# A change to a kernel

A Trainium2 kernel in raw Bass. Each change is traced through the code before it is run; then its result is given, and at the end why.

## The inputs

From the reference program:

~~~python
D_MODEL = 1024
BATCH = 1
SEQ = 512
DEPTH = 1
MIX_DIM = D_MODEL
RWKV_HEADS = 8
RWKV_HEAD_DIM = 64
RWKV_DIM = RWKV_HEADS * RWKV_HEAD_DIM
LORA_W = 64
LORA_A = 64
LORA_G = 128
DIFF_HEADS = 4
DIFF_HEAD_DIM = 64
DIFF_DIM = DIFF_HEADS * 2 * DIFF_HEAD_DIM
RWKV_COLS = 3 * RWKV_DIM + LORA_W + LORA_A + LORA_G
DIFF_COLS = 3 * DIFF_DIM
IN_COLS = RWKV_COLS + DIFF_COLS
Q_BLOCK = 128
D_FF = 2816
CONV_WIDTH = 3
DECAY_SCALE = math.exp(-0.5)
RWKV_LN_EPS = 64e-5
NORM_EPS = 1e-6
SUBLN_EPS = 1e-5
NEG_INF = -1e30
D_CONV = D_MODEL // 2
D_POOL = D_MODEL // 2
D_SC = D_MODEL // 2
CONV_A_K = 31
SC_K = 3
POOL_WINDOWS = (2, 4, 8, 16)
N_POOL_GROUPS = len(POOL_WINDOWS)
POOL_GROUP_DIM = D_POOL // N_POOL_GROUPS
POOL_OUT_DIM = D_MODEL // N_POOL_GROUPS
MAX_WINDOW = max(POOL_WINDOWS)
N_BRANCH = 3
PROJ_SPLITS = (D_CONV, 2 * D_CONV, 2 * D_CONV + D_POOL, 2 * D_CONV + D_POOL + D_SC,
               2 * D_CONV + D_POOL + 2 * D_SC, 2 * D_CONV + D_POOL + 3 * D_SC)
def setup_inputs(seed=0):
    out = dict(first_inputs(seed))
    for name, value in second_inputs(seed + 1).items():
        if name != "x":
            out[name + "_2"] = value
    return out
def setup_inputs(seed=0):
    import zlib
    import numpy as np
    out = dict(_drawn_inputs(seed))
    spreads = {}
    factors = {'k_k': 6.963,
     'ln_x_b': 4.177,
     'lambda_q1': 5.401,
     'conv_b': 2.723,
     'norm_mix_g_2': 3.634,
     'conv_a_b_2': 21.926,
     'ln_a_g_2': 34.076,
     'ln_a_b_2': 30.727,
     'pool_scale_2': 7.391,
     'norm_x_g_2': 8.0,
     'norm_mem_g_2': 8.0,
     'norm_ffn_g_2': 4.288,
     'b_rg_2': 29.867,
     'b_re_2': 49.485,
     'norm_f_g_2': 7.901}
    for name, (base, spread) in spreads.items():
        noise = np.random.default_rng([zlib.crc32(name.encode()), seed]).standard_normal(out[name].shape)
        drawn = base * np.exp(spread * noise) if base else spread * noise
        out[name] = __import__('jax').numpy.asarray(drawn.astype(out[name].dtype))
    for name, factor in factors.items():
        out[name] = (out[name] * factor).astype(out[name].dtype)
    return out
~~~

## The kernel

This version passes the check below. Parts that the changes do not touch are left out, as marked.

~~~python
import math
from contextlib import ExitStack
import concourse.bass as bass
from concourse import mybir
F32 = mybir.dt.float32
F32R = mybir.dt.float32r
ALU = mybir.AluOpType
ACT = mybir.ActivationFunctionType
AX = mybir.AxisListType
P = 128
D = 1024
S = 512
KT = D // P
TT = S // P
HD = 64
NCH = S // HD
# ... lines 17 to 19 left out
DECAY_SCALE = math.exp(-0.5)
LAM_INIT = 0.8 - 0.6 * math.exp(-0.3 * 0)
# ... lines 22 to 49 left out
PCOLS = [("ln_attn_pre", 8), ("mu", 14), ("w_decay0", 4), ("w_iclr0", 4), ("k_k", 4), ("k_a", 4), ("r_k", 4),
# ... lines 51 to 54 left out
CCOLS = [("ident", P), ("ones", P), ("blk", P), ("eps", 8), ("alibi", S), ("mask_nr", 2 * HD), ("mask_lv", LEVELS * HD),
         ("reset", S), ("spare", S), ("id64", HD), ("invcnt", 4 * POOL_PAD), ("rank", 4),
# ... lines 57 to 68 stand in the diff
        out[name] = (at, w)
        at += w
# ... lines 71 to 73 left out
def build(nc, xT, memT, wstream, params, consts, lora, poolw, normf, out):
    with ExitStack() as ctx:
# ... lines 76 to 79 left out
        def at(name, shape, offset, dt=F32):
# ... lines 81 to 98 left out
        sml = sb("sml", [64])
        rs, sd = sml[:, 0:4], sml[:, 4:8]
        lam_d, lam_e, lam_n, g08 = sml[:, 8:10], sml[:, 10:12], sml[:, 12:13], sml[:, 13:14]
        kn = sml[:, 32:40].rearrange("p (t h) -> p t h", h=2)
        vn = sml[:, 40:48].rearrange("p (t h) -> p t h", h=2)
        hn = sml[:, 48:52]
        mx = sml[:, 16:20]
        nmx = sml[:, 20:24]
        den = sml[:, 24:28]
        rden = sml[:, 28:32]
# ... lines 109 to 115 left out
        K = at("K", [4, S], ar + 8 * KB)
# ... lines 117 to 121 left out
        QT = at("QT", [4, S], ar + 40 * KB)
        KD = at("KD", [4, S], xt_off)
        DV = at("DV", [TT, S], xt_off + 8 * KB)
        SC = at("SC", [2, 2, S], ar + 48 * KB)
        SQO = sq
        ring = top_of["raw"] + 16 * KB
        AT = at("AT", [TT, S], ring + 40 * KB)
        Wt = [at("Wr", [8, S], top_of["raw"]), at("Wx", [8, S], x_off)]
        AR = at("AR", [TT, 2, P], x_off + 16 * KB)
        BT = at("BT", [S], x_off + 20 * KB)
        KH = at("KH", [S], x_off + 22 * KB)
# ... lines 133 to 145 left out
        GTt = [at(f"GT{i}", [NCH, HD], wo[i] + 10 * KB) for i in range(2)]
        STt = [at(f"ST{i}", [NCH, HD], wo[i] + 8 * KB) for i in range(2)]
        HSt = [at(f"HS{i}", [NCH, HD], wo[i] + 14 * KB) for i in range(2)]
# ... lines 149 to 216 left out
        mb = ctx.enter_context(nc.psum_tensor("mb", [P, 4, S], F32))
        def cs(name, a=0, b=None):
            o, w = CO[name]
            return cst[:, o + a:o + (w if b is None else b)]
# ... lines 221 to 223 left out
        ident, ones, blk = cs("ident"), cs("ones"), cs("blk")
# ... lines 225 to 229 left out
        acc_ready, evac, ev_used = sem("acc_ready"), sem("evac"), sem("ev_used")
# ... lines 231 to 234 left out
        names = ("lam_dot lora_act at_sc at_mx at_e at_p at_t at_te at_o at_sq at_ss at_sd at_done rk_up rk_upg "
                 "rk_sig rk_g rk_kk rk_cum rk_ksq rk_kss rk_kmx rk_ksd rk_exp rk_hat rk_bsum rk_bonus rk_tok "
# ... lines 237 to 244 left out
        def in_beats(main, side, pairs=4):
            for ct in range(pairs):
                for beat in BEATS:
                    if beat in main:
                        main[beat](ct)
                    for name in SIDE.get(beat, ()):
# ... lines 251 to 271 left out
            return (mb if hh else acc)[:, x if hh else 2 + x, :]
        def turn_bank(hh):
# ... lines 274 to 279 stand in the diff
            first = CO["alibi"][0]
            sp.dma_start(par[:, :], params).then_inc(in_par, 16)
# ... lines 282 to 362 left out
        def _(pe):
            mm = nc.tensor.matmul
            def mm3(out_, a, b, start, stop):
                mm(out_, a[0], b[0], start=start, stop=False)
                mm(out_, a[0], b[1], start=False, stop=False)
                return mm(out_, a[1], b[0], start=False, stop=stop)
# ... lines 369 to 397 left out
            def norm_sums(r, nt=TT):
                pe.wait_ge(sq_used, KT * (r + 1))
                for t in range(nt):
                    last = mm(mb[:, 0, t:t + 1], sqa[:, t * P:(t + 1) * P], ones[:, 0:1], start=True, stop=True)
                last.then_inc(st_sum, 1)
            def norm_spread(r, nt=TT):
                pe.wait_ge(rs_ready, NARROW[r])
                for t in range(nt):
                    last = mm(mb[:, 1, t * P:(t + 1) * P], rs[:, t:t + 1].to_broadcast([P, P]), ident,
# ... lines 407 to 411 left out
            def raw_blocks(name, r):
                for b in range(2):
                    n, t = B0[name] + b, T0[name] + 2 * b
                    begin_block(n, t)
                    for k in range(KT):
# ... lines 417 to 423 left out
                        if b == 0 and r in SUMMED:
                            pe.wait_ge(sq_ready, KT * r + k + 1)
                            mm(mb[:, 0, :], ones, sq[:, k % 2, :], start=(k == 0),
                               stop=(k == KT - 1)).then_inc(sq_used, 1)
                        elif b == 0 and k == KT - 1:
                            pe.wait_ge(sq_used, KT * (r + 1))
                            mm(mb[:, 0, :], ones, sqa[:, :], start=True, stop=True).then_inc(st_sum, 1)
            def pair_sums(dst, src):
                for t in range(TT):
                    last = mm(dst[:, 2 * t:2 * t + 2], src[:, t * P:(t + 1) * P],
                              blk.rearrange("p (h c) -> p h c", h=2)[:, :, 0], start=True, stop=True)
                return last
            def pair_spread(dst, src):
                for t in range(TT):
                    for hh in range(2):
                        last = mm(dst[HD * hh:HD * hh + HD, t * P:(t + 1) * P],
                                  src[:, t, hh:hh + 1].to_broadcast([P, HD]), ident, start=True, stop=True)
                return last
            def keys(ct):
                if ct < 4:
                    pe.wait_ge(s["rk_ksq"], ct + 1)
                    pair_sums(mb[:, 1, 8:16], Wt[ct % 2][:, 5, :]).then_inc(s["rk_kss"], 1)
# ... lines 446 to 457 left out
            def scores(u):
                h, i = divmod(u, TT)
# ... lines 460 to 477 stand in the diff
                for j in range(TT):
                    last = mm(mb[:, 3, j * P:S], DV[:, j, h * P:(h + 1) * P], AT[:, j, j * P:S],
                              start=(j == 0), stop=(j == TT - 1))
                last.then_inc(s["at_o"], 1)
            def head_sums(h):
                pe.wait_ge(s["at_sq"], h + 1)
                for t in range(TT):
                    last = mm(mb[:, 2, t:t + 1], SQO[:, 0, t * P:(t + 1) * P], ones[:, 0:1], start=True, stop=True)
                last.then_inc(s["at_ss"], 1)
            def head_spread(h):
                pe.wait_ge(s["at_rr"], h + 1)
                for t in range(TT):
                    last = mm(mb[:, 2, t * P:(t + 1) * P], hn[:, t:t + 1].to_broadcast([P, P]), ident,
                              start=True, stop=True)
                last.then_inc(s["at_sp"], 1)
            def up(ct):
# ... lines 494 to 503 left out
                mm(bank(0, 1), lor[0:64, 0, c], LO[0:64, :], start=True, stop=True)
                mm(bank(1, 1), lor[64:128, 0, c], LO[64:128, :], start=True, stop=True).then_inc(s["rk_up"], 1)
            def up_gate(ct):
                if ct < 4:
                    pe.wait_ge(s["rk_sig"], ct + 1)
                    mm(bank(0, 1), lor[:, 1, ct * P:(ct + 1) * P], GLO[:, :], start=True,
# ... lines 510 to 513 left out
            def turned_in(ct, i, a):
                if i:
                    pe.wait_ge(s["rk_toke"], 4 * ct + i)
                for t in range(TT):
                    last = nc.tensor.transpose(acc[:, 3, t * P:(t + 1) * P], a(t), ident)
                last.then_inc(s["rk_tok"], 1)
            def bonus(ct):
                pe.wait_ge(s["rk_toke"], 4 * ct + 4)
                mm(acc[:, 3, :], blk, Wt[ct % 2][:, 3, :], start=True, stop=True).then_inc(s["rk_bsum"], 1)
            def products(hh, x, left):
                ps = hp(hh)
                for t in range(TT):
                    for c in range(2):
                        o = t * P + HD * c
                        last = mm(bank(hh, x)[hp(c), t * P:(t + 1) * P].rearrange("p (a j) -> p a j", a=2),
# ... lines 529 to 535 stand in the diff
                    ps = hp(hh)
                    for t in range(TT):
                        for c in range(2):
                            o = t * P + HD * c
                            last = mm(turn_bank(hh)[hp(c), t * HD:(t + 1) * HD], AR[ps, t, 0, hp(c)],
# ... lines 541 to 544 left out
            def ak(ct):
                if ct:
# ... lines 547 to 552 stand in the diff
                    products(hh, 1, KH).then_inc(s["rk_ak"], 1)
            def by_halves(out_, left, right):
                for t in range(TT):
                    for c in range(2):
                        last = mm(out_[hp(c), t * HD:(t + 1) * HD], left(hp(c), t), right(hp(c), t),
                                  start=True, stop=True)
                return last
            def turn_t(hh):
                by_halves(turn_bank(hh), lambda p, t: Tm[p, hh, t, :],
                          lambda p, t: ident[p, p]).then_inc(s["rk_tt"], 1)
            def level(l):
                def run(ct):
                    for hh in range(2):
                        pe.wait_ge(s["rk_tm"], 6 * ct * 2 + 2 * (l - 1) + hh + 1)
# ... lines 567 to 572 stand in the diff
                        by_halves(bank(hh, 0), lambda p, t: TTm[p, hh, t, :],
                                  lambda p, t: Qm[p, hh, t, :]).then_inc(s["rk_t"], 1)
# ... lines 575 to 582 left out
                        turned_in(ct, 1, lambda t: V[:, ct, t * P:(t + 1) * P])
                    elif l == 3:
# ... lines 585 to 591 stand in the diff
                    else:
                        bonus(ct)
# ... lines 594 to 603 left out
            def wu(ct):
                for hh in range(2):
                    pe.wait_ge(s["rk_tte"], 12 * ct + 10 + hh + 1)
                    pe.wait_ge(s["rk_xe"], 2 * ct + hh + 1)
                    for t in range(TT):
                        for c in range(2):
                            last = mm(bank(hh, 0)[hp(c), t * P:(t + 1) * P], TTm[hp(c), hh, t, :],
                                      AXb[hp(c), t, hh].rearrange("p a b -> p (a b)"), start=True, stop=True)
                    last.then_inc(s["rk_wu"], 1)
            def gh(ct):
                for hh in range(2):
                    ps = hp(hh)
                    pe.wait_ge(s["rk_wue"], 2 * ct + hh + 1)
                    for c in range(NCH):
                        t, cp = c // 2, hp(c % 2)
                        g, h = slice(t * HD, (t + 1) * HD), slice(256 + t * HD, 256 + (t + 1) * HD)
                        mm(acc[ps, c % 2, g], WU[cp, hh, t, 0:HD], Btok[cp, t, ps], start=True, stop=True)
# ... lines 621 to 626 stand in the diff
                        for hh in range(2):
                            last = mm(bank(c, 1)[hp(hh), t * HD:(t + 1) * HD], WU[hp(c), hh, t, 0:HD],
                                      NR[hp(c), hh, t, 1, :], start=True, stop=True)
                    last.then_inc(s["rk_z"], 1)
            def y1(ct):
                for t in range(TT):
                    for c in range(2):
                        for hh in range(2):
                            o = acc[hp(hh), c, t * HD:(t + 1) * HD]
                            mm(o, WU[hp(c), hh, t, HD:P], NR[hp(c), hh, t, 1, :], start=True, stop=False)
                            last = mm(o, Vtok[hp(c), t, hp(hh)], AKRK[hp(c), hh, t, 1, :], start=False,
                                      stop=True)
                last.then_inc(s["rk_y1"], 1)
            def enter(c):
                def run(ct):
# ... lines 642 to 644 left out
                    for hh in range(2):
                        ps = slice(HD * hh, HD * hh + HD)
                        last = mm(mb[ps, 0, 0:HD], GTt[ct % 2][ps, c - 1, :], STt[ct % 2][ps, c - 1, :],
# ... lines 648 to 658 left out
            def y(ct):
# ... lines 660 to 663 left out
                for c in range(1, NCH):
                    for hh in range(2):
                        last = mm(acc[hp(hh), y_bank(ct), c * HD:(c + 1) * HD], STt[ct % 2][hp(hh), c, :],
# ... lines 667 to 671 left out
            def mu(ct):
                pe.wait_ge(s["rk_ys"], ct + 1)
                mm(mean_bank(ct), blk, Wt[ct % 2][:, 0, :], start=True, stop=True).then_inc(s["rk_mu"], 1)
                if ct == 3:
                    out_first((1,))
            def var(ct):
                pe.wait_ge(s["rk_dsq"], ct + 1)
                pair_sums(var_bank(ct), Wt[ct % 2][:, 2, :]).then_inc(s["rk_var"], 1)
                if ct == 3:
                    out_first((2,))
            up(0)
            up_gate(0)
            def last_mu(ct):
                if ct == 3:
                    mu(ct)
# ... lines 687 to 690 left out
            main = {"nr": nr, "ak": ak, "wu": wu, "gh": gh, "y1": y1, "y": y, "mu": last_mu, "var": last_var}
            main |= {f"l{l}": level(l) for l in range(1, LEVELS)} | {f"s{c}": enter(c) for c in range(2, NCH)}
            in_beats(main, {"scores": scores, "turn": turn, "head_out": head_out, "head_sums": head_sums,
                            "up": up, "up_gate": up_gate})
# ... lines 695 to 728 left out
            def pooled(m):
# ... lines 730 to 733 left out
                mm(mb[:, 2 + m % 2, :], pw[:, m // 2, (m % 2) * P:(m % 2 + 1) * P], PL[:, m // 2, :],
# ... lines 735 to 751 left out
            for b in range(4):
                n, t = B0["gate"] + 10 + b, T0["gate"] + 24 + 2 * b
                block_tiles(n, t, n % RING, t % 4)
                if b == 0:
                    pe.wait_ge(s["la_in"], 1)
                    mm(mb[:, 0, :], ones, sqa[:, :], start=True, stop=True).then_inc(s["la_mu"], 1)
                elif b == 1:
                    pe.wait_ge(s["la_sum"], 4)
                    for x in range(TT):
                        last = mm(mb[:, 1, x:x + 1], sqa[:, x * P:(x + 1) * P], ones[:, 0:1], start=True,
                                  stop=True)
                    last.then_inc(s["la_var"], 1)
                elif b == 2:
                    pe.wait_ge(s["la_rr"], 1)
                    for y in range(TT):
                        last = mm(mb[:, 1, y * P:(y + 1) * P], hn[:, y:y + 1].to_broadcast([P, P]), ident,
# ... lines 768 to 784 left out
            def x_scores(u):
# ... lines 786 to 789 left out
                for k in range(2):
                    last = mm(x_bank(u), QX[:, 2 * h + k, i * P:(i + 1) * P], KX[:, 2 * h + k, :],
                              start=(k == 0), stop=(k == 1))
                last.then_inc(s["xs_sc"], 1)
            def x_turn(u):
# ... lines 795 to 797 left out
                for j in range(2):
                    last = nc.tensor.transpose(mb[:, 2 + u % 2, j * P:(j + 1) * P], PX[:, u % 2, j * P:(j + 1) * P],
                                               ident)
                last.then_inc(s["xs_t"], 1)
            def x_out(h):
# ... lines 803 to 805 left out
                for v in range(2):
                    for j in range(2):
                        last = mm(acc[:, v, :], VX[:, j, h * 256 + v * P:h * 256 + (v + 1) * P], PTx[:, j, :],
# ... lines 809 to 831 left out
            for t in range(TT):
                last = nc.tensor.transpose(acc[:, t, 0:P], LGT[:, t * P:(t + 1) * P], ident)
            last.then_inc(s["rt_lg"], 1)
            def spread_gate(i, e):
# ... lines 836 to 839 left out
                for t in range(TT):
                    last = mm(mb[:, 2 + e % 2, t * P:(t + 1) * P], gcur[:, t, e:e + 1].to_broadcast([P, P]), ident,
# ... lines 842 to 865 left out
            def turn_rows(q):
                t, half = q // 2, q % 2
                for k in range(4):
                    last = nc.tensor.transpose(acc[:, 2 + q % 2, k * P:(k + 1) * P],
                                               XT[:, 4 * half + k, t * P:(t + 1) * P], ident)
                last.then_inc(s["f_tok"], 1)
            def gathered(i, first=False, last_group=False):
# ... lines 873 to 875 left out
                def turn_hidden(b):
# ... lines 877 to 881 left out
                    nc.tensor.transpose(mb[:, 2 + b % 2, 0:P], tmp[:, b % 2, P:2 * P], ident).then_inc(s["f_ht"], 1)
# ... lines 883 to 928 left out
            for q in range(8):
# ... lines 930 to 933 left out
                for k in range(4):
                    last = nc.tensor.transpose(mb[:, 2 + q % 2, k * P:(k + 1) * P],
                                               XTG[:, 4 * half + k, t * P:(t + 1) * P], ident)
                last.then_inc(s["f_tok"], 1)
            pe.wait_ge(s["f_mask"], 1)
            for t in range(TT + 1):
                for j in range(min(t + 1, TT)):
                    last = mm(mb[:, 0, t * 16:(t + 1) * 16], (uptor if j == t else onesr)[:, :],
# ... lines 942 to 966 left out
        def _(act):
            actv = nc.scalar.activation
            chain_n = [0]
            def link(ins):
                chain_n[0] += 1
                ins.then_inc(achain, 1)
                act.wait_ge(achain, chain_n[0])
# ... lines 974 to 1016 left out
            def norm_root(r, nt=TT, preload=True):
                if preload:
                    actv(sml[:, 60:61], cs("eps", 0, 1), ACT.Sqrt)
                if r in WIDE:
# ... lines 1021 to 1024 left out
                    actv(sqa[:, :], mb[:, 0, :], ACT.Sqrt, bias=cs("eps", 0, 1), scale=1.0 / D).then_inc(sd_ready, 1)
                    return
                else:
                    act.wait_ge(st_sum, OTHERS[r])
                    sums = mb[:, 0, 0:nt]
                actv(sd[:, 0:nt], sums, ACT.Sqrt, bias=cs("eps", 0, 1), scale=1.0 / D).then_inc(sd_ready, 1)
# ... lines 1031 to 1050 left out
            for b in range(13):
                if 0 < b < 10:
                    ahead(B0["in"] + b)
                if b == 10:
# ... lines 1055 to 1058 left out
                    actv(lam_e, lam_d, ACT.Exp).then_inc(s["lora_act"], 1)
                    act.wait_ge(s["rk_kk"], 1)
                    actv(Wt[0][:, 5, :], Wt[0][:, 4, :], ACT.Square).then_inc(s["rk_ksq"], 1)
                elif b == 11:
                    act.wait_ge(s["rk_kss"], 1)
                    actv(kn, mb[:, 1, 8:16].rearrange("p (t h) -> p t h", h=2), ACT.Sqrt).then_inc(s["rk_ksd"], 1)
                    actv(sml[:, 60:61], cs("eps", 0, 1), ACT.Exp)
                for t in (2 * b, 2 * b + 1):
# ... lines 1067 to 1069 left out
                    elif t < 18:
                        direct(t, QT[:, t - 14, :], acc[:, t % 4, :], 0.125)
# ... lines 1072 to 1077 left out
            def exp(u):
                w = (u % TT + 1) * P
                act.wait_ge(s["at_mx"], u + 1)
                for c in range(2):
                    x = 2 * (u % 2) + c
                    last = actv(SC[:, u % 2, c, 0:w], SC[:, u % 2, c, 0:w], ACT.Exp, bias=nmx[:, x:x + 1],
                                accum_out=den[:, x:x + 1])
# ... lines 1085 to 1094 stand in the diff
                actv(SQO[:, 0, :], mb[:, 3, :], ACT.Square).then_inc(s["at_sq"], 1)
            def head_root(h):
                act.wait_ge(s["at_ss"], h + 1)
                actv(hn, mb[:, 2, 0:TT], ACT.Sqrt, bias=cs("eps", 1, 2), scale=1.0 / P).then_inc(s["at_sd"], 1)
            def gbuf(ct):
                return ev[:, ct % 2, 2:S + 2]
            def up(ct):
                if ct < 4:
                    W = Wt[ct % 2]
# ... lines 1104 to 1106 left out
            def up_gate(ct):
                if ct < 4:
                    W = Wt[ct % 2]
                    act.wait_ge(s["rk_upg"], ct + 1)
                    actv(gbuf(ct), bank(0, 1), ACT.Copy).then_inc(s["rk_g"], 1)
            def key_square(ct):
                if ct < 4:
                    W = Wt[ct % 2]
                    act.wait_ge(s["rk_kk"], ct + 1)
                    actv(W[:, 5, :], W[:, 4, :], ACT.Square).then_inc(s["rk_ksq"], 1)
            def exps(ct):
                if ct < 4:
                    W = Wt[ct % 2]
                    act.wait_ge(s["rk_cum"], ct + 1)
                    actv(W[:, 6, :], W[:, 2, :], ACT.Exp)
                    actv(W[:, 7, :], W[:, 2, :], ACT.Exp, scale=-1.0)
                    actv(W[:, 3, :], W[:, 3, :], ACT.Exp).then_inc(s["rk_exp"], 1)
                    actv(sml[:, 60:61], cs("eps", 0, 1), ACT.Sqrt)
# ... lines 1125 to 1140 left out
            def turned_t(l):
                def run(ct):
# ... lines 1143 to 1145 left out
                    if l == 1:
                        if ct < 3:
                            act.wait_ge(s["rk_kss"], ct + 2)
# ... lines 1149 to 1165 stand in the diff
                    act.wait_ge(s["rk_wu"], 2 * ct + hh + 1)
                    actv(flat(WU[:, hh]), bank(hh, 0), ACT.Copy).then_inc(s["rk_wue"], 1)
            def gh(ct):
# ... lines 1169 to 1171 left out
            def mu(ct):
                W = Wt[ct % 2]
                act.wait_ge(s["rk_d"], ct + 1)
                actv(W[:, 2, :], W[:, 1, :], ACT.Square).then_inc(s["rk_dsq"], 1)
            def var(ct):
                act.wait_ge(s["rk_var"], ct + 1)
                actv(vn, var_bank(ct)[:, 0:2 * TT].rearrange("p (t h) -> p t h", h=2), ACT.Sqrt, bias=cs("eps", 2, 3),
                     scale=1.0 / HD).then_inc(s["rk_sd"], 1)
            def affine(ct):
                W = Wt[ct % 2]
                act.wait_ge(s["rk_vs"], 2 * ct + 2)
                actv(W[:, 1, :], W[:, 1, :], ACT.Identity, bias=pr("ln_x_b", ct),
                     scale=pr("ln_x_w", ct)).then_inc(s["rk_sd"], 1)
            def before_mu(ct):
                key_square(ct + 1)
                if ct:
                    mu(ct - 1)
            def last_mu(ct):
                if ct == 3:
                    mu(ct)
# ... lines 1192 to 1194 left out
            up(0)
            up_gate(0)
            exps(0)
            main = {"ak": before_mu, "wu": wu, "gh": gh, "mu": last_mu, "var": last_var}
            main |= {f"l{l}": turned_t(l) for l in range(1, LEVELS)}
            in_beats(main, {"exp": exp, "turned": turned, "head_square": head_square, "head_root": head_root,
                            "up": up, "up_gate": up_gate, "exps": exps})
# ... lines 1202 to 1282 left out
            for b in range(4):
# ... lines 1284 to 1294 left out
                elif b == 1:
                    actv(sml[:, 60:61], cs("eps", 0, 1), ACT.Sqrt)
                    act.wait_ge(s["la_var"], 1)
                    actv(hn, mb[:, 1, 0:TT], ACT.Sqrt, bias=cs("eps", 0, 1),
# ... lines 1299 to 1339 left out
            def x_exp(u):
                act.wait_ge(s["xs_mx"], u + 1)
                actv(EXx[:, u % 2, :], x_bank(u), ACT.Exp, bias=nmx[:, u % 4:u % 4 + 1],
# ... lines 1343 to 1375 left out
            actv(sml[:, 60:61], cs("eps", 0, 1), ACT.Sqrt)
# ... lines 1377 to 1386 left out
            def gathered(i, first=False, last=False):
# ... lines 1388 to 1415 left out
                if last:
                    actv(sml[:, 63:64], cs("eps", 0, 1), ACT.Sqrt)
# ... lines 1418 to 1435 left out
            for x in range(2):
                a, e = ((1, 2), (11, 12))[x]
                act.wait_ge(s["rt_sub"], 1 + x)
                actv(rt[:, e, :], rt[:, a, :], ACT.Exp).then_inc(s["rt_exp"], 1)
# ... lines 1440 to 1450 left out
            def row_sums(first, per):
                for t in range(TT):
# ... lines 1453 to 1455 left out
                    link(actv(fsd[:, t:t + 1], fss[:, t:t + 1], ACT.Sqrt, bias=cs("eps", 0, 1), scale=1.0 / D))
                    act.nop().then_inc(s["fs_ready"], 1)
            chained = chain_n[0]
            with act.If(crowded > 0):
# ... lines 1460 to 1464 left out
                actv(sml[:, 63:64], cs("eps", 0, 1), ACT.Sqrt)
# ... lines 1466 to 1472 left out
            with act.Else():
                act.nop().then_inc(s["f_ye"], 1)
                actv(sml[:, 62:63], cs("eps", 0, 1), ACT.Silu)
# ... lines 1476 to 1481 left out
        def _(dve):
            v = nc.vector
            state = {"sem": dchain, "base": 0, "n": 0}
            def link(ins):
                state["n"] += 1
                ins.then_inc(state["sem"], 1)
                dve.wait_ge(state["sem"], state["base"] + state["n"])
# ... lines 1489 to 1584 left out
            dsts = [LO[:, :], GLO[:, :]] + [K[:, c, :] for c in range(4)] + [R[:, c, :] for c in range(4)] \
                + [V[:, c, :] for c in range(4)]
            for t, dst in enumerate(dsts):
# ... lines 1588 to 1592 left out
                v.scalar_tensor_tensor(out=dst, in0=tmp[:, t % 2, :], scalar=pr("mu", t), in1=e[:, 2:S + 2],
# ... lines 1594 to 1607 left out
            link(v.tensor_scalar(g08, pr("subln", 0), 1.0 - LAM_INIT, None, ALU.mult))
            link(v.tensor_scalar(pr("k_a", 0, 4), pr("k_a", 0, 4), 0.5, None, ALU.mult))
# ... lines 1610 to 1628 stand in the diff
                dve.wait_ge(s["at_e"], u + 1)
                link(v.reciprocal(rden[:, x:x + 2], den[:, x:x + 2]))
                link(v.tensor_scalar(rden[:, x + 1:x + 2], rden[:, x + 1:x + 2], lam_n, None, ALU.mult))
                link(v.tensor_scalar(a, a, rden[:, x:x + 1], None, ALU.mult))
                v.scalar_tensor_tensor(out=a, in0=b, scalar=rden[:, x + 1:x + 2], in1=a, op0=ALU.mult,
                                       op1=ALU.add).then_inc(s["at_p"], 1)
            def head_norm(h):
                dve.wait_ge(s["at_sp"], h + 1)
                link(v.tensor_scalar(tmp[:, 0, :], mb[:, 2, :], g08, None, ALU.mult))
                v.tensor_tensor(OO[:, h, :], mb[:, 3, :], tmp[:, 0, :], ALU.mult).then_inc(s["at_done"], 1)
# ... lines 1639 to 1641 left out
            def decay(ct):
                if ct < 4:
                    W = Wt[ct % 2]
                    dve.wait_ge(s["rk_sig"], ct + 1)
                    link(v.tensor_scalar(W[:, 0, :], W[:, 0, :], -0.5 * DECAY_SCALE, -0.5 * DECAY_SCALE, ALU.mult, ALU.add))
                    link(v.tensor_tensor_scan(W[:, 2, :], cs("reset"), W[:, 0, :], 0.0, ALU.mult, ALU.add))
                    v.tensor_tensor(W[:, 3, :], W[:, 2, :], W[:, 0, :], ALU.subtract).then_inc(s["rk_cum"], 1)
            def keys(ct):
                if ct < 4:
                    v.tensor_scalar(Wt[ct % 2][:, 4, :], K[:, ct, :], pr("k_k", ct), None,
                                    ALU.mult).then_inc(s["rk_kk"], 1)
            def keys_by_norm(ct):
                if ct < 4:
                    W = Wt[ct % 2]
                    dve.wait_ge(s["rk_ks"], ct + 1)
                    v.tensor_tensor(W[:, 4, :], W[:, 4, :], mb[:, 1, :], ALU.mult).then_inc(s["rk_kmx"], 1)
            def pc_of(ct):
                a = Wt[ct % 2][:, 6, :].rearrange("p (c j) -> p c j", c=NCH)
                return a[:, :, HD - 1:HD].to_broadcast([P, NCH, HD])
            def mix_in(ks):
                for k in ks:
                    split(R[:, k, :] if k < 4 else OO[:, k - 4, :], MX[k][0][:, :], MX[k][1][:, :], s["mixed"])
            def scaled(ct):
                if ct == 4:
                    low(B0["out"])
                else:
                    W = Wt[ct % 2]
                    Kc = K[:, ct, :]
# ... lines 1670 to 1678 left out
            def hats(ct):
                if ct < 4:
                    W = Wt[ct % 2]
# ... lines 1682 to 1684 left out
            def by_chunk(a):
                return a.rearrange("p (c j) -> p c j", c=NCH)
            def hat_r(ct):
                if ct == 4:
                    mix_in((0, 1))
                else:
# ... lines 1691 to 1702 stand in the diff
                    mix_in((2, 4))
                else:
                    W = Wt[ct % 2]
                    v.scalar_tensor_tensor(out=AR[:, :, 0, :], in0=by_tok(W[:, 4, :]), scalar=-1.0,
# ... lines 1707 to 1725 stand in the diff
                                ALU.mult)
            def by_tok(a):
                return a.rearrange("p (t c) -> p t c", t=TT)
# ... lines 1729 to 1734 stand in the diff
                    masked(NR, hh, 0)
                    dve.wait_ge(s["rk_q"], 12 * ct + hh + 1)
                    link(v.tensor_tensor(Qm[:, hh], by_tok(turn_bank(hh)), lv(0), ALU.mult))
                    v.tensor_tensor(Tm[:, hh], Qm[:, hh], cs("id64").unsqueeze(1).to_broadcast([P, TT, HD]),
                                    ALU.add).then_inc(s["rk_tm"], 1)
            def ak(ct):
                if ct:
                    mu(ct - 1)
# ... lines 1743 to 1750 stand in the diff
                        dve.wait_ge(s["rk_q"], 12 * ct + 2 * l + hh + 1)
                        v.tensor_tensor(Qm[:, hh], by_tok(bank(hh, 0)[:, 0:TT * HD]), lv(l),
                                        ALU.mult).then_inc(s["rk_qm"], 1)
                    if ct and l == 2:
# ... lines 1755 to 1762 stand in the diff
                        normed(ct - 1, 1)
                    for hh in range(2):
                        dve.wait_ge(s["rk_t"], 10 * ct + 2 * (l - 1) + hh + 1)
# ... lines 1766 to 1777 stand in the diff
                                ALU.add).then_inc(s["rk_gs"], 1)
                v.tensor_copy(ST[:, 1, :], HS[:, 0, :]).then_inc(s["rk_st"], 1)
# ... lines 1780 to 1783 left out
            def y1(ct):
# ... lines 1785 to 1789 left out
                v.tensor_copy(Wt[ct % 2][:, 0, 0:HD], BON[:, 0:HD])
# ... lines 1791 to 1796 left out
            def y(ct):
                dve.wait_ge(s["rk_y"], ct + 1)
                v.tensor_tensor(Wt[ct % 2][:, 0, HD:], acc[:, y_bank(ct), HD:], BON[:, HD:], ALU.add).then_inc(s["rk_ys"], 1)
            def mu(ct):
                W = Wt[ct % 2]
# ... lines 1802 to 1807 left out
            def normed(ct, step):
                W = Wt[ct % 2]
                if step == 0:
                    dve.wait_ge(s["rk_vs"], 2 * ct + 1)
                    v.tensor_tensor(W[:, 1, :], W[:, 1, :], mb[:, 1, :], ALU.mult).then_inc(s["rk_vs"], 1)
                else:
                    dve.wait_ge(s["rk_sd"], 2 * ct + 2)
                    v.tensor_tensor(R[:, ct, :], W[:, 1, :], ev[:, ct % 2, 2:S + 2], ALU.mult).then_inc(s["rk_done"], 1)
            def last_mu(ct):
                if ct == 3:
                    mu(ct)
                    head_norm(ct)
# ... lines 1820 to 1826 left out
            decay(0)
            scaled(0)
# ... lines 1829 to 1839 stand in the diff
            v.tensor_tensor(R[:, 3, :], Wt[1][:, 1, :], ev[:, 1, 2:S + 2], ALU.mult).then_inc(s["rk_done"], 1)
            dve.wait_ge(s["rk_done"], 4)
            mix_in((3,))
# ... lines 1843 to 1989 left out
            for g in range(4):
# ... lines 1991 to 2002 left out
                link(v.tensor_tensor(tmp[:, 0, 0:POOL_PAD], cur[:, POOL_PAD:2 * POOL_PAD],
                                     cs("invcnt", g * POOL_PAD, (g + 1) * POOL_PAD), ALU.mult))
# ... lines 2005 to 2329 left out
def pack(inputs):
    import numpy as np
    g = {n: np.asarray(a) for n, a in inputs.items()}
    W = {n: g[n][0] for n in ("w_in", "w_out", "w_up", "w_down", "w_in_2", "w_a_out_2", "w_c_out_2", "w_o_2",
                              "w_xq_2", "w_xkv_2", "w_xo_2", "w_e_gate_2", "w_e_up_2", "w_e_down_2")}
# ... lines 2335 to 2339 left out
    tiles = []
# ... lines 2341 to 2378 left out
    mu = cols(g["mu_shift"][0])
# ... lines 2380 to 2410 left out
def constants():
# ... lines 2412 to 2414 left out
    same = i // HD == j // HD
# ... lines 2416 to 2418 left out
    eps = np.broadcast_to(np.array([[1e-6, 1e-5, 64e-5] + [0.0] * 5]), (P, 8))
# ... lines 2420 to 2441 left out
~~~

## The check

Each version is built for the chip and then run in the instruction-level simulator with its race detector on. The run must end, and the outputs must be finite and agree with the reference within bounds. A version can fail by a data race, a semaphore race, a deadlock, NaN or inf, wrong values, a read of memory that it has not written, or a refusal by the build. The simulator fills memory that was never written with NaN and refuses most reads of bytes that still belong to an earlier tile. The race detector takes semaphore waits and drains, with what follows from them, as order. Queue order serves between TensorE's matmuls and transposes, except in the row-tile case below; on another engine it does not order a compute instruction's write after an earlier compute instruction's read, whatever the distance. It also counts as data races, when nothing orders them, two engines on one PSUM bank and 32-partition quadrant, reads included; two matmuls from different row tiles of one tiling mode into one bank and quadrant; and two Pool instructions in which different Q7 cores both read or both write the same 16 partitions, the cores being counted from each operand's start partition. A wait on an engine's compute instruction covers its earlier compute instructions. Most reads of SBUF or PSUM bytes last written under another tensor's name are refused, padding included.

## Change 1, to the kernel above

~~~diff
--- before.py
+++ after.py
@@ -57,12 +57,10 @@
          ("upto", P), ("count", P), ("token", 2 * TT), ("base", 16)]
 BEATS = ["nr", "ak", "l1", "l2", "l3", "l4", "l5", "x", "wu", "gh", "s2", "s3", "y1", "s4", "s5", "s6", "s7",
          "y", "mu", "var"]
-SIDE = {"l1": ["scores0", "max0"], "l2": ["exp0", "weights0"],
-        "l3": ["turn0", "turned0", "scores1", "max1"], "l4": ["exp1", "weights1"],
-        "l5": ["turn1", "turned1", "scores2"], "x": ["max2"], "wu": ["exp2", "weights2"],
-        "gh": ["turn2", "turned2"], "s2": ["up", "scores3", "max3"], "s3": ["decay", "up_gate", "exp3", "exps"],
+SIDE = {"l1": ["scores0", "scores1"], "l2": ["max1"], "l3": ["weights1"], "l4": ["scores2"], "x": ["weights2"],
+        "wu": ["turn2", "turned2"], "s2": ["up", "max3"], "s3": ["decay", "up_gate", "exp3", "exps"],
         "s4": ["weights3", "scaled"], "s5": ["turn3", "turned3", "hats", "hat_r"], "s6": ["out", "square", "hat"],
-        "s7": ["sums", "ends_r"], "y": ["root"], "mu": ["ends"]}
+        "s7": ["sums", "more"], "y": ["root"], "mu": ["ends"]}
 def offsets(cols):
     at, out = 0, {}
     for name, w in cols:
@@ -274,6 +272,13 @@
             return acc[:, 1 - hh, 0:TT * HD]
         def hp(c):
             return slice(HD * c, HD * c + HD)
+        def score_of(u, c):
+            i = u % TT
+            w = (i + 1) * P
+            return mb[:, 2 + c, P * (i == 1):P * (i == 1) + w]
+        def turned_of(u):
+            i = u % TT
+            return mb[:, 2, P * (i == 1):P * (i == 1) + (i + 1) * P]
         block = ctx.enter_context(nc.Block())
         @block.sync
         def _(sp):
@@ -460,18 +465,18 @@
                 if u == 0:
                     pe.wait_ge(evac, 26)
                 else:
-                    pe.wait_ge(s["at_te"], u)
+                    pe.wait_ge(s["at_te"], u - (i == 1))
                     if i == 0:
                         pe.wait_ge(s["at_done"], h)
                 w = (i + 1) * P
                 for c in range(2):
-                    last = mm(mb[:, 2 + c, 0:w], QT[64 * c:64 * c + 64, h, i * P:(i + 1) * P],
+                    last = mm(score_of(u, c), QT[64 * c:64 * c + 64, h, i * P:(i + 1) * P],
                               KD[64 * c:64 * c + 64, h, 0:w], start=True, stop=True)
                 last.then_inc(s["at_sc"], 1)
             def turn(u):
-                pe.wait_ge(s["at_p"], u + 1)
+                pe.wait_ge(s["at_p"], u + 1 + (u % TT == 0))
                 for j in range(u % TT + 1):
-                    last = nc.tensor.transpose(mb[:, 2, j * P:(j + 1) * P], SC[:, u % 2, 0, j * P:(j + 1) * P], ident)
+                    last = nc.tensor.transpose(turned_of(u)[:, j * P:(j + 1) * P], SC[:, u % 2, 0, j * P:(j + 1) * P], ident)
                 last.then_inc(s["at_t"], 1)
             def head_out(h):
                 pe.wait_ge(s["at_te"], TT * (h + 1))
@@ -529,7 +534,7 @@
                                   left[ps, o:o + HD], AR[ps, t, :, hp(c)], start=True, stop=True)
                 return last
             def nr(ct):
-                pe.wait_ge(s["rk_hat"], 2 * ct + 1)
+                pe.wait_ge(s["rk_hat"], 3 * ct + 1)
                 for hh in range(2):
                     products(hh, 0, BT).then_inc(s["rk_nr"], 1)
                 for hh in range(2):
@@ -547,6 +552,7 @@
                     mu(ct - 1)
                 else:
                     pe.wait_ge(s["rk_g"], 1)
+                pe.wait_ge(s["rk_hat"], 3 * ct + 2)
                 for hh in range(2):
                     if hh and ct:
                         pe.wait_ge(s["rk_d"], ct)
@@ -567,6 +573,9 @@
                         by_halves(bank(hh, 0), lambda p, t: NR[p, hh, t, 0, :],
                                   lambda p, t: Tm[p, hh, t, :]).then_inc(s["rk_q"], 1)
                         turn_t(hh)
+                    if l == 4:
+                        turn(TT * ct)
+                        turn(TT * ct + 1)
                     for hh in range(2):
                         pe.wait_ge(s["rk_qm"], 10 * ct + 2 * (l - 1) + hh + 1)
                         pe.wait_ge(s["rk_tte"], 12 * ct + 2 * (l - 1) + hh + 1)
@@ -585,7 +594,7 @@
                         if ct:
                             pe.wait_ge(s["rk_vs"], 2 * ct)
                         key_spread(ct + 1)
-                        pe.wait_ge(s["rk_hat"], 2 * ct + 2)
+                        pe.wait_ge(s["rk_hat"], 3 * ct + 3)
                         turned_in(ct, 2, lambda t: Wt[ct % 2][:, 0, t * P:(t + 1) * P])
                     elif l == 4:
                         turned_in(ct, 3, lambda t: Wt[ct % 2][:, 2, t * P:(t + 1) * P])
@@ -621,6 +630,7 @@
                         mm(acc[ps, c % 2, h], Btok[cp, t, ps], WU[cp, hh, t, HD:P], start=True, stop=False)
                         last = mm(acc[ps, c % 2, h], Ktok[cp, t, ps], Vtok[cp, t, ps], start=False, stop=True)
                     last.then_inc(s["rk_gh"], 1)
+                scores(TT * ct + 3)
                 pe.wait_ge(s["rk_bonus"], ct + 1)
                 for c in range(2):
                     for t in range(TT):
@@ -1085,10 +1095,10 @@
                 last.then_inc(s["at_e"], 1)
             def turned(u):
                 h, i = divmod(u, TT)
-                act.wait_ge(s["at_t"], u + 1)
+                act.wait_ge(s["at_t"], u + 1 + (i == 0))
                 if i == 0 and h:
                     act.wait_ge(s["at_o"], h)
-                actv(AT[:, 0:i + 1, i * P:(i + 1) * P], mb[:, 2, 0:(i + 1) * P].rearrange("p (a b) -> p a b", b=P),
+                actv(AT[:, 0:i + 1, i * P:(i + 1) * P], turned_of(u).rearrange("p (a b) -> p a b", b=P),
                      ACT.Copy).then_inc(s["at_te"], 1)
             def head_square(h):
                 act.wait_ge(s["at_o"], h + 1)
@@ -1149,17 +1159,24 @@
                         if ct:
                             var(ct - 1)
                         roots(ct + 1)
-                        actv(sml[:, 60:61], cs("eps", 0, 1), ACT.Exp)
                         act.wait_ge(s["rk_tok"], 4 * ct + 1)
                         actv(AXb[:, :, :, 0, :], acc[:, 3, :].rearrange("p (t h c) -> p t h c", t=TT, h=2),
                              ACT.Copy).then_inc(s["rk_toke"], 1)
                     elif l < LEVELS - 1:
+                        if l == 2:
+                            actv(sml[:, 60:61], cs("eps", 0, 1), ACT.Exp)
+                        if l < 4:
+                            exp(TT * ct + l - 2)
+                        else:
+                            turned(TT * ct)
+                            turned(TT * ct + 1)
+                            if ct:
+                                affine(ct - 1)
                         copied(ct, l - 1, flat((Vtok, Btok, Ktok)[l - 2][:, :, :]))
-                        if ct and l == 3:
-                            affine(ct - 1)
                     elif l == LEVELS - 1:
                         ax(ct)
                         turned_t(LEVELS)(ct)
+                        exp(TT * ct + 2)
                 return run
             def wu(ct):
                 for hh in range(2):
@@ -1610,19 +1627,24 @@
             v.tensor_scalar(pr("w_decay0", 0, 8), pr("w_decay0", 0, 8), 0.5, None, ALU.mult).then_inc(s["lora_act"], 1)
             v.tensor_scalar(GLO[:, :], GLO[:, :], 0.5, 0.5, ALU.mult, ALU.add).then_inc(s["lora_act"], 1)
             lowered[0] = B0["out"] + 3
-            def att_max(u):
+            def att_scaled(u):
                 h, i = divmod(u, TT)
                 w = (i + 1) * P
                 slope = 2.0 ** (-8.0 * (h + 1) / 4)
-                dve.wait_ge(s["at_sc"], u + 1)
+                dve.wait_ge(s["at_sc"], u + 1 + (i == 0))
                 if u >= 2:
                     dve.wait_ge(s["at_t"], u - 1)
                 for c in range(2):
                     link(v.scalar_tensor_tensor(out=SC[:, u % 2, c, 0:w], in0=cs("alibi", S - w, S), scalar=slope,
-                                                in1=mb[:, 2 + c, 0:w], op0=ALU.mult, op1=ALU.add))
+                                                in1=score_of(u, c), op0=ALU.mult, op1=ALU.add))
+            def att_top(u):
+                w = (u % TT + 1) * P
                 x = slice(2 * (u % 2), 2 * (u % 2) + 2)
                 link(v.tensor_reduce(mx[:, x], SC[:, u % 2, :, 0:w], AX.X, ALU.max))
                 v.tensor_scalar(nmx[:, x], mx[:, x], -1.0, None, ALU.mult).then_inc(s["at_mx"], 1)
+            def att_max(u):
+                att_scaled(u)
+                att_top(u)
             def att_weights(u):
                 w, x = (u % TT + 1) * P, 2 * (u % 2)
                 a, b = SC[:, u % 2, 0, 0:w], SC[:, u % 2, 1, 0:w]
@@ -1691,12 +1713,6 @@
                     W = Wt[ct % 2]
                     dve.wait_ge(s["rk_exp"], ct + 1)
                     v.tensor_tensor(AR[:, :, 1, :], by_tok(R[:, ct, :]), by_tok(W[:, 6, :]), ALU.mult)
-                    link(v.tensor_tensor(KH[:, :], K[:, ct, :], W[:, 7, :], ALU.mult))
-            def ends_r(ct):
-                if ct == 4:
-                    mix_in((5, 6))
-                else:
-                    v.tensor_tensor(by_chunk(Wt[ct % 2][:, 2, :]), by_chunk(KH[:, :]), pc_of(ct), ALU.mult)
             def hat(ct):
                 if ct == 4:
                     dve.wait_ge(s["at_t"], 16)
@@ -1707,19 +1723,27 @@
                                            in1=by_tok(W[:, 3, :]), op0=ALU.mult, op1=ALU.mult)
                     v.scalar_tensor_tensor(out=BT[:, :], in0=W[:, 1, :], scalar=0.5, in1=W[:, 7, :], op0=ALU.mult,
                                            op1=ALU.mult).then_inc(s["rk_hat"], 1)
+            def more_in(ct):
+                if ct == 4:
+                    mix_in((5, 6))
+            def key_hat(ct):
+                v.tensor_tensor(KH[:, :], K[:, ct, :], Wt[ct % 2][:, 7, :], ALU.mult).then_inc(s["rk_hat"], 1)
             def last_in(ct):
                 if ct == 4:
                     dve.wait_ge(s["at_done"], 4)
                     mix_in((7,))
             def ends(ct):
                 W = Wt[ct % 2]
-                dve.wait_ge(s["rk_hat"], 2 * ct + 1)
+                dve.wait_ge(s["rk_hat"], 3 * ct + 2)
+                v.tensor_tensor(by_chunk(W[:, 2, :]), by_chunk(KH[:, :]), pc_of(ct), ALU.mult)
                 v.tensor_tensor(by_chunk(W[:, 0, :]), by_chunk(BT[:, :]), pc_of(ct), ALU.mult)
                 v.scalar_tensor_tensor(out=W[:, 3, :], in0=R[:, ct, :], scalar=pr("r_k", ct), in1=K[:, ct, :],
                                        op0=ALU.mult, op1=ALU.mult).then_inc(s["rk_hat"], 1)
             def bonus(ct):
                 dve.wait_ge(s["rk_bsum"], ct + 1)
                 v.tensor_tensor(BON[:, :], acc[:, 3, :], V[:, ct, :], ALU.mult).then_inc(s["rk_bonus"], 1)
+                link(v.tensor_tensor(GTt[ct % 2][:, :, :], cs("id64").unsqueeze(1).to_broadcast([P, NCH, HD]), pc_of(ct),
+                                     ALU.mult))
             def masked(dst, hh, x):
                 mask = cs("mask_nr").unsqueeze(1).to_broadcast([P, TT, P])
                 v.tensor_tensor(dst[:, hh].rearrange("p t a b -> p t (a b)"), by_tok(bank(hh, x)), mask,
@@ -1729,6 +1753,7 @@
             def lv(l):
                 return cs("mask_lv", l * HD, (l + 1) * HD).unsqueeze(1).to_broadcast([P, TT, HD])
             def nr(ct):
+                key_hat(ct)
                 keys(ct + 1)
                 for hh in range(2):
                     dve.wait_ge(s["rk_nr"], 2 * ct + hh + 1)
@@ -1743,8 +1768,6 @@
                 for hh in range(2):
                     dve.wait_ge(s["rk_ak"], 2 * ct + hh + 1)
                     masked(AKRK, hh, 1)
-                if ct:
-                    head_norm(ct - 1)
             def level(l):
                 def run(ct):
                     for hh in range(2):
@@ -1755,8 +1778,13 @@
                         var(ct - 1)
                     if l == 2:
                         key_root(ct + 1)
-                    if ct and l == 3:
-                        normed(ct - 1, 0)
+                        att_max(TT * ct)
+                    if l == 5:
+                        att_scaled(TT * ct + 2)
+                    if l == 3:
+                        if ct:
+                            normed(ct - 1, 0)
+                        att_weights(TT * ct)
                     if l == 4:
                         keys_by_norm(ct + 1)
                     if ct and l == 4:
@@ -1766,12 +1794,14 @@
                         v.tensor_tensor(Tm[:, hh], Tm[:, hh], by_tok(bank(hh, 0)[:, 0:TT * HD]),
                                         ALU.add).then_inc(s["rk_tm"], 1)
                     if l == 1:
+                        if ct:
+                            head_norm(ct - 1)
                         ends(ct)
+                    if l == 5:
+                        att_top(TT * ct + 2)
                 return run
             def gh(ct):
                 GT, ST, HS = GTt[ct % 2], STt[ct % 2], HSt[ct % 2]
-                link(v.tensor_tensor(GT[:, :, :], cs("id64").unsqueeze(1).to_broadcast([P, NCH, HD]), pc_of(ct),
-                                     ALU.mult))
                 dve.wait_ge(s["rk_hs"], ct + 1)
                 g2 = GT[:, :, :].rearrange("p (t a) j -> p a t j", a=2)
                 v.tensor_tensor(g2, g2, acc[:, 0:2, 0:256].rearrange("p a (t j) -> p a t j", t=TT),
@@ -1829,11 +1859,10 @@
             hats(0)
             hat_r(0)
             hat(0)
-            ends_r(0)
             main = {"nr": nr, "ak": ak, "x": bonus, "gh": gh, "y1": y1, "y": y, "mu": last_mu, "var": last_var}
             main |= {f"l{l}": level(l) for l in range(1, LEVELS)} | {f"s{c}": enter(c) for c in range(2, NCH)}
             in_beats(main, {"max": att_max, "weights": att_weights, "head_root": head_root,
-                            "decay": decay, "hat_r": hat_r, "scaled": scaled, "hats": hats, "hat": hat, "ends": last_in, "ends_r": ends_r})
+                            "decay": decay, "hat_r": hat_r, "scaled": scaled, "hats": hats, "hat": hat, "ends": last_in, "more": more_in})
             dve.wait_ge(s["rk_vs"], 7)
             link(v.tensor_tensor(Wt[1][:, 1, :], Wt[1][:, 1, :], mb[:, 1, :], ALU.mult))
             link(v.tensor_scalar(Wt[1][:, 1, :], Wt[1][:, 1, :], pr("ln_x_w", 3), pr("ln_x_b", 3), ALU.mult, ALU.add))
~~~

### Trace

1. Hunks in order.
 - SIDE: attention units move between beats, "ends_r" becomes "more", and units 0 and 1 become a pair.
 - score_of and turned_of: unit i==1 uses columns 128..383 of mb banks 2 and 3 (2 only once transposed); other units start at column 0.
 - scores and turn: new at_te and at_p thresholds. turn(0) and turn(1) go into PE level 4, and scores(3) into PE gh.
 - rk_hat: three increments per ct. PE nr waits 3ct+1, ak 3ct+2, l3 3ct+3.
 - ACT: turned waits one more for i==0. exp(0), exp(1), turned(0), turned(1) and exp(2) enter the levels, affine moves from l3 to l4, and the Exp preload moves to l2.
 - DVE: att_max is split. KH moves from hat_r to key_hat in nr, and W[:,2] moves from ends_r to ends. GT moves from gh to bonus, and head_norm from ak to l1.

2. PSUM, units 0 and 1. Is a bank read while PE still writes it?
 - scores(0) fills mb[:,2..3,0:128] and scores(1) fills 128:384, back to back in l1. scores(1) waits at_te >= 1-1 = 0.
 - att_scaled(0) waits at_sc >= 0+1+1 = 2 and att_scaled(1) waits 2, so DVE reads only after both writes.
 - The next PE write to bank 2 is turn(0), which waits at_p >= 2, so both weights, and hence both score reads, are done.
 - turned(0) waits at_t >= 2, so ACT starts after both transposes.
 - scores(2) waits at_te >= 2. Nothing overlaps.

3. The start flag: scores(1) with start=True clears bits over the whole bank, as the Trainium skill's PSUM page states, but not data. Unit 0's product is a single complete matmul, so nothing accumulates afterwards. For row tiles, c=0 (partitions 0..63) always goes to bank 2 and c=1 to bank 3, so two row tiles never share a bank here. Widths: turned_of(1) is 256 columns, two blocks of 128, matching AT[:,0:2,128:256].

4. Later units.
 - u=2: PE scores(2) in side l4, at_sc = 3. att_scaled(2) in DVE l5 waits 3. turn(2) waits at_p >= 3.
 - u=3: scores(3) waits at_te >= 3, att_scaled(3) waits at_sc >= 4, and head_out waits at_te >= 4.
 - u=4: scores(4) waits at_te >= 4 and at_done >= 1. scores(5) waits at_te >= 4 and follows it on PE. att_scaled(4) waits at_sc >= 6.
 - u=12 and 13 repeat this with at_sc >= 14 for both.

5. SC, mx, nmx, den and rden slots. att_scaled(2) reuses slot 0 and waits at_t >= 1. turn(0) waited at_p >= 2, so the reads by weights(0), exp(0) and the transpose are all behind it. att_top(2) rewrites nmx[0:2] after that. att_scaled(4) waits at_t >= 3 and att_scaled(5) waits 4. den is rewritten by exp(2) behind at_mx >= 3, later than the linked reciprocal of unit 0. Each slot is freed by a semaphore and not by queue order.

6. Does the new level order deadlock? ct=1 is the fullest trip.
 - l1: DVE takes rk_q and rk_t, then head_norm(0) raises at_done. PE scores(4) sits after main l1, so rk_t is already issued. The place of head_spread is left out; its producers belong to the preceding beats.
 - l2: ACT copies rk_tte before exp(4). DVE finishes Qm before att_max(4), whose scores came in l1. PE needs only rk_qm and rk_tte.
 - l3: exp(5) needs max1 from DVE side l2, and weights(4) needs exp(4).
 - l4: PE turn(4) needs at_p >= 6, from DVE side l3. ACT then does turned(4), turned(5) and affine(0). DVE normed(0,1) waits rk_sd >= 2 from affine, after it has raised rk_qm. affine waits rk_vs >= 2 from normed(0,0) in l3. PE's turns precede its rk_qm wait but need nothing from DVE l4.
 - l5: att_scaled(6) needs scores(6), PE side l4, behind at_te >= 6 from ACT l4. exp(6) follows the rk_tte copies on ACT, so PE wu is not held behind att_top.
 - wu and gh: turn(6) needs weights(6) from side x, turned(6) follows, then scores(7) in PE gh. The wait on rk_bonus comes after, and bonus runs in DVE beat x.
 No cycle shows.

7. rk_hat counts. DVE order is hat(0) = 1, key_hat(0) = 2, ends(0) = 3, hat(1) = 4 at s6, key_hat(1) = 5, ends(1) = 6, up to 12. PE waits 1, 2, 3, then 4, 5, 6. hat(4) adds none. One engine increments it in program order, and the thresholds agree.

8. KH. key_hat(ct) reads Wt[ct%2][:,7], covered by hat_r's rk_exp wait. It overwrites KH read by PE ak(ct-1), covered by DVE's rk_ak waits, and by ends(ct-1), covered by later links. ends waits rk_hat >= 3ct+2 before reading KH and BT and before overwriting W[:,3] that hat read. The last writer of W[:,2] before ends is decay; ACT's read of it is behind rk_exp. PE reads W[:,2] at l4, after waiting 3ct+3 at l3. The removed prologue ends_r(0) is replaced by ends(0).

9. What did the removed link in hat_r also cover? In the prologue hats(0), hat_r(0), hat(0) now run with only the rk_exp wait between them, and hat reads W[:,1,:] and W[:,4,:]. If hats writes W[:,1,:] without a link, that read is an unordered DVE read after write, which the Trainium skill's Vector page says DRAIN does not cover. The three body lines of hats are left out, so this stays open and cannot carry a verdict. Within the loop, s6's enter stands between them, its body also unseen.

10. GT in bonus. GTt[ct%2] was last read by PE in ct-2, with many DVE waits on PE since. The write is linked, so gh's in-place add is ordered. pc_of reads W[:,6], untouched until the next use of that W. Some of the regions at wo[i] that share bytes with it are left out; of the printed tensors, `Wt` overlaps +10..+12 KB with its row 5.

11. head_norm in l1 reads mb banks 2 and 3. The only PE writes there afterwards are scores, behind at_done. more_in(4) at s7 mixes OO 1 and 2, made by head_norm(1) and head_norm(2), the latter at l1 of ct=3. It needs the argument ct+1 for "more", as "ends_r" received; the dispatch lines are left out.

12. Weighing. No printed line yields a fault. The riskiest new access is ACT and DVE sharing bank 2 with the paired units, closed by `pe.wait_ge(s["at_p"], u + 1 + (u % TT == 0))` and its two sister waits. What remains is the lost link before hat(0), which would show as a data race if hats is unlinked. The forecast is a pass, with that reservation.

Verdict before the run: it passes the check (chance of passing: 66 in 100).

### Result

The version passed the check.

## Why change 1 passed

A near version failed with a data race:

~~~text
PsumBankConflict: PSUM bank conflict (core 0): PE WRITE(mb) and the earlier PE WRITE(mb) both use PSUM bank 6, partitions 0-31, and nothing orders them: the earlier instruction is PE instruction #841 and engine PE is only synchronized with PE instructions through #816. PSUM collision: two Tensor Engine matmuls from different row tiles (stationary operands at SBUF partitions 0 and 64, tiling mode 64x128) write the same PSUM bank quadrant (partitions 0-127 and 0-127) without ordering. The PE array runs different row tiles of one tiling mode concurrently; on trn2 this is NRT error 1004 (PSUM_COLLISION) at 4 or more fp32 columns per matmul and silently wrong sums at 1-2 columns.
[cut]
~~~

From that version to this one:

~~~diff
--- before.py
+++ after.py
@@ -276,5 +276,5 @@
             i = u % TT
             w = (i + 1) * P
-            return mb[:, 2 + i, c * w:(c + 1) * w] if i < 2 else mb[:, 2 + c, 0:w]
+            return mb[:, 2 + c, P * (i == 1):P * (i == 1) + w]
         def turned_of(u):
             i = u % TT
@@ -475,5 +475,5 @@
                 last.then_inc(s["at_sc"], 1)
             def turn(u):
-                pe.wait_ge(s["at_p"], u + 1)
+                pe.wait_ge(s["at_p"], u + 1 + (u % TT == 0))
                 for j in range(u % TT + 1):
                     last = nc.tensor.transpose(turned_of(u)[:, j * P:(j + 1) * P], SC[:, u % 2, 0, j * P:(j + 1) * P], ident)
@@ -1632,5 +1632,5 @@
                 w = (i + 1) * P
                 slope = 2.0 ** (-8.0 * (h + 1) / 4)
-                dve.wait_ge(s["at_sc"], u + 1)
+                dve.wait_ge(s["at_sc"], u + 1 + (i == 0))
                 if u >= 2:
                     dve.wait_ge(s["at_t"], u - 1)
~~~

The fragile place is the pair of score products. For c = 0 and 1 the operands `QT[64 * c:64 * c + 64, h, ...]` and `KD[64 * c:64 * c + 64, h, 0:w]` start at SBUF partitions 0 and 64, so the two matmuls come from different row tiles. Queue order does not hold those apart. The check states this, and the PSUM page forbids different row tiles in one bank at the same time.

The near version put both halves of units 0 and 1 in one bank: `mb[:, 2 + i, c * w:(c + 1) * w]`, so unit 0 used columns 0 to 127 and 128 to 255 of `mb` bank 2. Its message names two PE writes to `mb` in bank 6, from partitions 0 and 64. Bank 6 is likely index 2 of `mb`, and the pair likely one such unit's c = 0 and c = 1.

`mb[:, 2 + c, P * (i == 1):P * (i == 1) + w]` gives each row tile its own bank, as the kernel before the change did with `mb[:, 2 + c, 0:w]`.

Both units now occupy banks 2 and 3. So `at_sc` gains one for unit 0, keeping DVE out until unit 1 is written, and `at_p` gains one, keeping `turn(0)` off bank 2 until unit 1's scores are read. Either wait missing alone was not run.

On a chip. No chip run of this version is shown, and a pass in the simulator leaves that open.

The trace in hindsight. The forecast was right. Step 3 decided it: c = 0 goes to bank 2 and c = 1 to bank 3, so no two row tiles share a bank. Step 2 closed the waits of 2 on `at_sc`, `at_p` and `at_t`.

Steps 6 and 11 each hold a false statement. Step 6 says that in l2 "PE needs only rk_qm and rk_tte", but PE's `level` first waits on `rk_tm`; DVE raises that in l1 before `head_norm`, so no cycle follows. Step 11: "The only PE writes there afterwards are scores". `turn`, `head_sums` and `head_spread` also write bank 2 and `head_out` bank 3; they follow scores, so the conclusion stands.

Steps 6, 9, 10 and 11 leaned on left-out lines: the start of `turned_t`, the body of `hats`, the regions at `wo[i]`, the dispatch. The run settles step 9's doubt: no race was reported without the link in `hat_r`. It also shows that the rest builds and ends under this checker.

To carry over. When score tiles are repacked in PSUM, check the SBUF start partition of each matmul's operands: products of one tiling mode from partitions 0 and 64 that write the same partition quadrants need separate banks, or a wait or an explicit drain between them. If two units then share those banks, recount each wait that lets a reader or the next writer in.
